# A change to a kernel

A Trainium2 kernel in raw Bass. Each change is traced through the code before it is run; then its result is given, and at the end why.

## The inputs

From the reference program:

~~~python
D_MODEL = 1024
BATCH = 1
SEQ = 1024
DEPTH = 1
DEC_BATCH = 8
DEC_SEQ = 1
PAST_LEN = 2048
PAGE_SIZE = 128
N_HEADS = 8
HEAD_DIM = 64
ATTN_WIDTH = N_HEADS * HEAD_DIM
IDX_HEADS = 4
IDX_DIM = 64
TOPK_MAX = 256
QUERY_BLOCK = 128
ROPE_THETA = 500000.0
ROPE_FRACTION = 4
CHUNK = 128
GMLP_GROUPS = 4
GMLP_WIDTH = D_MODEL // 2
N_GROUPS = 4
EXPERTS_PER_GROUP = 8
EXPERT_DIM = D_MODEL // 4
TOP_K_IN_GROUP = 2
LN_EPS = 1e-5
DEEPNORM_ALPHA = (2 * DEPTH) ** 0.25
DEEPNORM_BETA = (8 * DEPTH) ** -0.25
NEG_INF = -1e30
kernel_name = 'hybrid_dsa_gmlp_hmoe_decode_step'
~~~

The reference program's inputs, by name, type and shape:

~~~text
x_prompt: float32 [1, 1024, 1024]
x_sample: float32 [8, 1, 1024]
cache_k: float32 [160, 128, 8, 64]
cache_v: float32 [160, 128, 8, 64]
cache_kidx: float32 [160, 128, 64]
page_table: int32 [8, 16]
w_in: float32 [1024, 4932]
gate_bias: float32 [2, 1024]
ln_v_g: float32 [512]
ln_v_b: float32 [512]
w_spatial: float32 [4, 128, 128]
b_spatial: float32 [4, 128]
w_branch_a: float32 [512, 1024]
w_branch_b: float32 [512, 1024]
w_o: float32 [1024, 1024]
ln1_g: float32 [1024]
ln1_b: float32 [1024]
w_router_group: float32 [1024, 4]
b_router_group: float32 [4]
w_router_expert: float32 [4, 1024, 8]
b_router_expert: float32 [4, 8]
w_expert_gate: float32 [4, 8, 1024, 256]
w_expert_up: float32 [4, 8, 1024, 256]
w_expert_down: float32 [4, 8, 256, 1024]
ln2_g: float32 [1024]
ln2_b: float32 [1024]
~~~

## The kernel

This version passes the check below. Parts that the changes do not touch are left out, as marked.

~~~python
import math
from contextlib import ExitStack
import numpy as np
import concourse.bass as bass
from concourse import mybir
F32 = mybir.dt.float32
BF16 = mybir.dt.bfloat16
I32 = mybir.dt.int32
U32 = mybir.dt.uint32
ALU = mybir.AluOpType
ACT = mybir.ActivationFunctionType
AX = mybir.AxisListType
P = 128
D = 1024
KC = D // P
SEQ = 1024
N_SAMPLE = 8
NT = SEQ // P
# ... lines 19 to 22 left out
AW = HEADS * HD
# ... lines 24 to 44 left out
    def __call__(self, ins, wait=True):
# ... lines 46 to 51 left out
def project_and_score(nc, ins, outs, keep, scratch):
    BH = N_SAMPLE * IDX_HEADS
    PAIRS = N_SAMPLE // 2
    FEW = 32
    with nc.cleanup_on_exit(), ExitStack() as ctx:
        def sb(name, shape, dt=F32):
            return ctx.enter_context(nc.sbuf_tensor(name, shape, dt))
        def sem(name):
            return nc.alloc_semaphore(name)
        ident, wi, score, score_s, x_all, early = (keep[n] for n in ("ident", "wi", "score", "score_s", "x_all", "early"))
# ... lines 62 to 82 left out
        ps = keep["ps_mixer"]
        TURN, DOT = 2, 4
        FEW_BANK, WI_BANK = 6, 7
        cols = [(0, AW), (AW, 2 * AW), (IDX0, W_QKVI), (2 * AW, 3 * AW)]
        FIRST_BANKS = (0, 1, 4, 5)
        w_in = [sem(f"w_in{k}") for k in range(KC)]
        x_in = [sem(f"x_in{t}") for t in range(NT)]
# ... lines 90 to 94 left out
        acc_full = sem("acc_full")
        acc_read = sem("acc_read")
# ... lines 97 to 108 left out
        few_read = sem("few_score_read")
        dots = sem("dots")
        rectified = sem("rectified")
        summed = sem("heads_summed")
        few_uv_full = sem("few_uv_full")
# ... lines 114 to 127 stand in the diff
                return N_PAIRS * len(PAIR_SLOTS) + 4 * (t - FIRST_SINGLE) + what
            return (t - 1) // 2 * len(PAIR_SLOTS) + PAIR_SLOTS.index(what)
        def act_reads(n):
            per_slot = PAIR_ACT_READS * N_PAIRS + (1, 1, 2, 1) * (NT - FIRST_SINGLE)
            return AFTER_FEW + 5 + sum(per_slot[:n + 1])
        def dve_reads(n):
            return sum((PAIR_DVE_READS * N_PAIRS)[:n + 1])
        def filled(n):
            return 1 + 4 + n + 1
        def qi_slot(t):
            return slot(t, 2) if t >= FIRST_SINGLE else slot(t, "qi_a" if t % 2 else "qi_b")
        def v_read(t):
            if t == 0:
                return AFTER_FEW + 5
            return act_reads(slot(t, 3) if t >= FIRST_SINGLE else slot(t, "v_a" if t % 2 else "v_b"))
        sums = keep["score_all"][:, 0:2 * HALF * AW].rearrange("p (n k c) -> p n k c", n=2, c=AW)
        wq, wk = (w[:, :, n * AW:(n + 1) * AW] for n in range(2))
        t1, t2, t3 = sums[:, 0], sums[:, 1], wk[:, 0:HALF]
        t4 = relus[:].rearrange("p (k c) -> p k c", c=AW)
        s1, s2, s3 = (qT[:, :, t * P:(t + 1) * P] for t in (5, 6, 7))
        s4, u3, p1 = (kT[:, :, t * P:(t + 1) * P] for t in (5, 6, 7))
        def by_four(rows):
            return rows.rearrange("p (n q) -> p n q", q=P)
        def chunk_no(t, c):
            return 1 + 3 * t + c
        block = ctx.enter_context(nc.Block())
# ... lines 154 to 170 left out
        def _(sp):
            def load_x(t):
                sp.dma_start(x_all[:, :, t * P:(t + 1) * P], ins["x_tiles"][t]).then_inc(x_in[t], 16)
            sp.dma_start(x_few[:], ins["x_few"]).then_inc(few_in, 16)
            sp.dma_start(w[:, 0, 0:2 * AW], ins["w_qkvi"][0, :, 0:2 * AW]).then_inc(w_first_in, 16)
            sp.dma_start(x_all[:, 0, 0:P], ins["x_tiles"][0, :, 0, :]).then_inc(x_first_in, 16)
            for k in range(KC):
                c0 = 0 if k else 2 * AW
                sp.dma_start(w[:, k, c0:], ins["w_qkvi"][k, :, c0:]).then_inc(w_in[k], 16)
                if k == 0:
                    sp.dma_start(x_all[:, 1:, 0:P], ins["x_tiles"][0, :, 1:, :]).then_inc(x_in[0], 16)
# ... lines 182 to 188 left out
            sp.dma_start(x_all[:, :, SEQ:], ins["x_tiles"][NT, :, :, 0:N_SAMPLE]).then_inc(rest_in, 16)
# ... lines 190 to 196 left out
            for t in range(NT):
# ... lines 198 to 201 left out
                if t == NT - 1:
                    sp.wait_ge(acc_full, filled(slot(NT - 1, 3)))
# ... lines 204 to 208 left out
                sp.wait_ge(acc_read, v_read(t))
# ... lines 210 to 225 left out
        def _(pe):
            def first_tiles():
                def first_few(k, bs):
                    for b in bs:
                        c0, c1 = cols[b]
                        mm = nc.tensor.matmul(ps[b * FEW:(b + 1) * FEW, FEW_BANK, 0:c1 - c0], x_few[:, k, :], w[:, k, c0:c1],
                                              start=(k == 0), stop=(k == KC - 1))
                    if k == KC - 1:
                        mm.then_inc(acc_full, 1)
                def first_rows(k, bs):
                    for b in bs:
                        c0, c1 = cols[b]
                        mm = nc.tensor.matmul(ps[:, FIRST_BANKS[b], 0:c1 - c0], x_all[:, k, 0:P], w[:, k, c0:c1],
                                              start=(k == 0), stop=(k == KC - 1))
                        if k == KC - 1:
                            mm.then_inc(acc_full, 1)
# ... lines 242 to 249 left out
                pe.wait_ge(x_in[0], 16)
                for k in range(1, KC):
                    pe.wait_ge(w_in[k], 16)
                    first_few(k, range(4))
                    first_rows(k, range(4))
                for k in range(KC):
                    mm = nc.tensor.matmul(ps[0:N_SAMPLE, WI_BANK, 0:IDX_HEADS], x_few[:, k, 0:N_SAMPLE],
                                          w[:, k, W_QKVI - IDX_HEADS:W_QKVI], start=(k == 0), stop=(k == KC - 1))
                mm.then_inc(picked, 1)
            def wait_for_bank(n):
# ... lines 260 to 269 stand in the diff
            def multiply(n, left, right):
                wait_for_bank(n)
                for k in range(HALF):
                    mm = nc.tensor.matmul(ps[:, n % 2, :], left[:, k, :], right[:, k, :],
                                          start=(k == 0), stop=(k == HALF - 1))
                mm.then_inc(acc_full, 1)
            def make_pair(a):
                q = a // 2
                x_a, x_b = (x_all[:, :, t * P:(t + 1) * P] for t in (a, a + 1))
                pe.wait_ge(x_in[a], 16)
                make(a, 2, slot(a, "qi_a"))
                if a == 1:
                    turn_few()
                turn(a - 1)
# ... lines 284 to 299 stand in the diff
                multiply(slot(a, "p7"), s3, t3)
# ... lines 301 to 314 stand in the diff
                for n in range(AW // P):
                    mm = nc.tensor.transpose(ps[:, TURN, n * P:(n + 1) * P], zs[:, n * P:(n + 1) * P], ident[:])
                mm.then_inc(turned_full, 1)
            def turn(t):
                pe.wait_ge(roped, t + 2)
                for c, heads in enumerate((range(2 * HEADS, ROPE_HEADS + 1, 2), range(0, HEADS, 2), range(HEADS, 2 * HEADS, 2))):
                    no = chunk_no(t, c)
                    if no >= 2:
                        pe.wait_ge(turned_read, no - 1)
                    for n, h in enumerate(heads):
                        mm = nc.tensor.transpose(ps[:, TURN + no % 2, n * P:(n + 1) * P],
                                                 z[t % 2][:, h * HD:(h + 2) * HD], ident[:])
                    mm.then_inc(turned_full, 1)
            def pick():
                pe.wait_ge(turned_read, 1)
                pe.wait_ge(acc_read, AFTER_FEW + 4)
# ... lines 331 to 339 left out
            def few_dot(i):
                if i == 0:
                    pe.wait_ge(diag_ready, 4)
                    pe.wait_ge(acc_read, AFTER_FEW + 5)
                pe.wait_ge(lower_in[i % 2], 16 * PAGES * (i // 2 + 1))
                pe.wait_ge(upper_in[i % 2], 16 * PAGES * (i // 2 + 1))
                for c in range(QUARTERS):
                    mm = nc.tensor.matmul(ps[c * BH:(c + 1) * BH, DOT, :], qi_diag[:, i * BH:(i + 1) * BH],
                                          kidx[i % 2][:, c * 512:(c + 1) * 512], start=(i == 0), stop=(i == PAIRS - 1))
                mm.then_inc(few_dots, 1)
# ... lines 350 to 354 left out
            def few_score(c):
                pe.wait_ge(few_rectified, 2)
                if c < QUARTERS:
                    mine = slice(c * BH, (c + 1) * BH)
                    nc.tensor.matmul(ps[0:N_SAMPLE, DOT + c, :], wi_diag[mine, :], relu_s[mine, :],
                                     start=True, stop=True).then_inc(few_scored, 1)
                else:
                    nc.tensor.matmul(ps[0:N_SAMPLE, DOT, 0:1], wi_diag[0:BH, :], relu_own,
                                     start=True, stop=True).then_inc(few_scored, 1)
            def score_dots(n):
                t, p = units[n]
                pe.wait_ge(turned_read, chunk_no(t, 0) + 1)
                pe.wait_ge(rectified, 2 * n)
                if n == 0:
                    pe.wait_ge(few_read, 5)
                width = (t + 1) * P
                for c in range(0, width, 512):
                    c1 = min(width, c + 512)
                    for e in range(2):
                        mm = nc.tensor.matmul(ps[:, DOT + 2 * e + c // 512, 0:c1 - c],
                                              qki[e * HD:(e + 1) * HD, p, t * P:(t + 1) * P],
                                              qki[e * HD:(e + 1) * HD, 2, c:c1], start=True, stop=True)
                        if c1 == width:
                            mm.then_inc(dots, 1)
            def make_few_uv(ks):
                for k in ks:
                    if k == 0:
                        pe.wait_ge(early_in, 16 * KC // 2)
                        pe.wait_ge(acc_read, act_reads(slot(NT - 1, 2)))
# ... lines 384 to 386 left out
                        mm = nc.tensor.matmul(ps[g * FEW:g * FEW + N_SAMPLE, FEW_UV_BANK, 0:QUARTER], x_few[:, k, 0:N_SAMPLE],
                                              w_uv(k)[:, g * QUARTER:(g + 1) * QUARTER], start=(k == 0), stop=(k == KC - 1))
                if ks[-1] == KC - 1:
                    mm.then_inc(few_uv_full, 1)
# ... lines 391 to 411 stand in the diff
                score_dots(n)
                make_few_uv(range(KC // 2, KC - 2) if n < len(units) - 1 else range(KC - 2, KC))
            pe.wait_ge(acc_read, act_reads(slot(NT - 1, 3)))
            for k in range(KC // 2):
                nc.tensor.matmul(ps[:, V_BANK, :], x_all[:, k, 0:P], w_uv(k)[:, GW:2 * GW], start=(k == 0), stop=False)
        @block.scalar
        def _(act):
            def read_first():
                act.wait_ge(acc_full, 1)
                act.wait_ge(few_cleared, 1)
                wide = W_QKVI - IDX0
                nc.scalar.copy(zs[:, 0:wide], ps[:, FEW_BANK, 0:wide]).then_inc(acc_read, 1)
                for rows in (slice(0, 2 * FEW), slice(3 * FEW, 4 * FEW)):
                    nc.scalar.copy(zs[rows, wide:], ps[rows, FEW_BANK, wide:AW]).then_inc(acc_read, 1)
                act.wait_ge(picked, 1)
                nc.scalar.mul(wi[0:N_SAMPLE, TILES - 1, :], ps[0:N_SAMPLE, WI_BANK, 0:IDX_HEADS],
                              HD ** -0.5 * IDX_HEADS ** -0.5).then_inc(acc_read, 1)
            def wait_for_rows(t):
                if t == 1:
                    act.wait_ge(few_out, 64)
                    act.wait_ge(turned_full, 1)
                else:
                    act.wait_ge(stored[t % 2], 48 * (t // 2))
            def read(t, g, n=None):
                bank = FIRST_BANKS[g] if t == 0 else n % 2
                act.wait_ge(acc_full, 1 + g + 1 if t == 0 else filled(n))
                if g < 2:
                    nc.scalar.copy(z[t % 2][:, g * AW:(g + 1) * AW], ps[:, bank, :]).then_inc(acc_read, 1)
                elif g == 2:
                    nc.scalar.copy(z[t % 2][:, 2 * AW:ROPE_HEADS * HD],
                                   ps[:, bank, 0:W_QKVI - IDX0 - IDX_HEADS]).then_inc(acc_read, 1)
                    nc.scalar.mul(wi[:, t, :], ps[:, bank, W_QKVI - IDX0 - IDX_HEADS:W_QKVI - IDX0],
                                  HD ** -0.5 * IDX_HEADS ** -0.5).then_inc(acc_read, 1)
                else:
                    nc.scalar.copy(vb[t % 2][:], ps[:, bank, :]).then_inc(acc_read, 1)
            def read_pair(a):
                wait_for_rows(a)
                read(a, 2, slot(a, "qi_a"))
                read(a, 3, slot(a, "v_a"))
                n = slot(a, "p1")
                act.wait_ge(acc_full, filled(n))
                if a > 1:
                    act.wait_ge(blended, dve_reads(slot(a - 2, "p2")))
                nc.scalar.copy(p1, by_four(ps[:, n % 2, :])).then_inc(acc_read, 1)
                if a == 3:
                    act.wait_ge(few_dots, PAIRS)
# ... lines 458 to 466 stand in the diff
                    u = 2 * n + e
                    act.wait_ge(dots, u + 1)
                    if n >= 1:
                        act.wait_ge(summed, u - 1)
                    banks = ps[:, DOT + 2 * e:DOT + 2 * e + 2, :].rearrange("p b c -> p (b c)")
                    nc.scalar.activation(relu[e][:, 0:width], banks[:, 0:width], ACT.Relu).then_inc(rectified, 1)
            def read_score(c, n):
                act.wait_ge(few_scored, n)
                bank, width = (DOT + c, 512) if c < 4 else (DOT, 1)
                nc.scalar.copy(score_s[:, c * 512:c * 512 + width], ps[0:N_SAMPLE, bank, 0:width]).then_inc(few_read, 1)
            act.wait_ge(table_in, 16)
            load_pages(act, 0, 1)
            read_first()
            for g in range(4):
# ... lines 481 to 497 stand in the diff
        @block.vector
        def _(dve):
            step = Chain(dve, dve_step)
            def rotate(rows, heads, t):
# ... lines 502 to 509 left out
                step(nc.vector.tensor_tensor(x1, part[0], part[1], ALU.subtract), wait=False)
                step(nc.vector.tensor_tensor(x2, part[2], part[3], ALU.add))
            def rotate_few():
                dve.wait_ge(acc_read, 3)
# ... lines 514 to 517 left out
            def rotate_tile(t):
                if t == 0:
                    dve.wait_ge(acc_read, AFTER_FEW + 3)
                else:
                    dve.wait_ge(acc_read, act_reads(qi_slot(t)) - 1)
                if 1 <= t < FIRST_SINGLE:
                    dve.wait_ge(blended, dve_reads(slot(t, "p3")))
                zt = z[t % 2]
                rotate(slice(0, P), zt[:, 0:ROPE_HEADS * HD].rearrange("p (h d) -> p h d", d=HD), t)
                nc.vector.tensor_copy(zt[:, ROPE_HEADS * HD:ZW], zt[:, (ROPE_HEADS - 1) * HD:ROPE_HEADS * HD]).then_inc(roped, 1)
# ... lines 528 to 532 left out
            def read_turned(t):
                for c, (to, n) in enumerate(((qki, 3), (qT, 4), (kT, 4))):
                    no = chunk_no(t, c)
                    dve.wait_ge(turned_full, no + 1)
                    nc.vector.tensor_copy(to[:, :, t * P:(t + 1) * P],
                                          ps[:, TURN + no % 2, 0:n * P].rearrange("p (n q) -> p n q", q=P)).then_inc(turned_read, 1)
            def make_diagonals():
                dve.wait_ge(picked, 2)
                for odd, q0 in enumerate((0, HD)):
# ... lines 542 to 547 left out
                dve.wait_ge(acc_read, AFTER_FEW)
# ... lines 549 to 555 left out
            def sum_heads(n):
                t, p = units[n]
                dve.wait_ge(acc_read, act_reads(qi_slot(t)))
                s = score[t][:]
                for e in range(2):
                    u = 2 * n + e
                    r, weight = relu[e][:, 0:(t + 1) * P], wi[:, t, 2 * p + e:2 * p + e + 1]
                    dve.wait_ge(rectified, u + 1)
                    if p == 0 and e == 0:
                        last = nc.vector.tensor_scalar(s, r, weight, None, ALU.mult)
                    else:
                        dve.wait_ge(summed, u)
                        last = nc.vector.scalar_tensor_tensor(s, r, weight, s, ALU.mult, ALU.add)
                    last.then_inc(summed, 1)
                if p == 1:
                    dve.wait_ge(summed, 2 * n + 2)
                    step(nc.vector.tensor_tensor(s[:, t * P:], s[:, t * P:], cap[:], ALU.min), wait=False)
            def sum_weights(k):
                dve.wait_ge(w_in[k + HALF], 16)
                nc.vector.tensor_tensor(t1[:, k], wk[:, k], wq[:, k], ALU.subtract).then_inc(weight_sums, 1)
                dve.wait_ge(weight_sums, 3 * k + 1)
                nc.vector.tensor_tensor(t2[:, k], wk[:, k + HALF], t1[:, k], ALU.subtract).then_inc(weight_sums, 1)
                dve.wait_ge(weight_sums, 3 * k + 2)
                nc.vector.tensor_tensor(t4[:, k], t2[:, k], wq[:, k + HALF], ALU.subtract).then_inc(weight_sums, 1)
            def sum_rows(a):
                q = a // 2
                low_a, high_a = (x_all[:, n * HALF:(n + 1) * HALF, a * P:(a + 1) * P] for n in range(2))
                low_b, high_b = (x_all[:, n * HALF:(n + 1) * HALF, (a + 1) * P:(a + 2) * P] for n in range(2))
                dve.wait_ge(x_in[a], 16)
                dve.wait_ge(x_in[a + 1], 16)
                nc.vector.tensor_tensor(s1, low_b, high_b, ALU.add).then_inc(row_sums, 1)
                dve.wait_ge(row_sums, 4 * q + 1)
                nc.vector.tensor_tensor(s2, s1, low_a, ALU.subtract).then_inc(row_sums, 1)
                nc.vector.tensor_tensor(s3, low_a, low_b, ALU.subtract).then_inc(row_sums, 1)
                dve.wait_ge(row_sums, 4 * q + 2)
                nc.vector.tensor_tensor(s4, high_a, s2, ALU.subtract).then_inc(row_sums, 1)
            def blend(a):
                (q_a, k_a), (q_b, k_b) = ([by_four(z[t % 2][:, n * AW:(n + 1) * AW]) for n in range(2)] for t in (a, a + 1))
                n = slot(a, "p6")
                dve.wait_ge(acc_full, filled(n))
                dve.wait_ge(acc_read, act_reads(slot(a, "p1")))
                nc.vector.tensor_tensor(k_a, by_four(ps[:, n % 2, :]), p1, ALU.add).then_inc(blended, 1)
                n = slot(a, "p2")
                dve.wait_ge(acc_full, filled(n))
                nc.vector.tensor_tensor(q_a, by_four(ps[:, n % 2, :]), p1, ALU.add).then_inc(blended, 1)
                n = slot(a, "p7")
# ... lines 602 to 608 stand in the diff
                dve.wait_ge(stored[(a + 1) % 2], 48 * ((a + 1) // 2))
                dve.wait_ge(blended, dve_reads(n) - 2)
                nc.vector.tensor_tensor(k_b, by_four(ps[:, n % 2, :]), u3, ALU.add).then_inc(blended, 1)
                nc.vector.tensor_tensor(k_a, by_four(ps[:, n % 2, :]), k_a, ALU.add).then_inc(blended, 1)
                n = slot(a, "p4")
                dve.wait_ge(acc_full, filled(n))
                nc.vector.tensor_tensor(q_b, u3, by_four(ps[:, n % 2, :]), ALU.subtract).then_inc(blended, 1)
                n = slot(a, "p3")
                dve.wait_ge(acc_full, filled(n))
                dve.wait_ge(blended, dve_reads(n) - 2)
                nc.vector.tensor_tensor(k_a, by_four(ps[:, n % 2, :]), k_a, ALU.add).then_inc(blended, 1)
            nc.vector.memset(zs, 0.0).then_inc(few_cleared, 1)
            step(nc.vector.memset(qi_diag[:], 0.0))
            for k in range(HALF):
                sum_weights(k)
# ... lines 624 to 653 stand in the diff
def wait_alone(eng, sem, value, idle):
    eng.wait_ge(sem, value)
    eng.sem_inc(idle, 1)
def staggered(eng, n, stages, par=2, loop=True):
# ... lines 658 to 672 left out
PIECES = [(n * PIECE, PIECE) for n in range(3)]
FIRST_PIECE, FIRST_BANK = 1, 3
FIRST_LOGITS = (4, 2)
def choose_keys_and_gate(nc, ins, outs, keep, scratch):
    with nc.cleanup_on_exit(), ExitStack() as ctx:
        def sb(name, shape, dt=F32):
            return ctx.enter_context(nc.sbuf_tensor(name, shape, dt))
# ... lines 680 to 682 left out
        x_all, front, w_uv = keep["x_all"], keep["front"], keep["w_uv"]
# ... lines 684 to 723 left out
        ps = keep["ps_mixer"]
# ... lines 725 to 794 left out
        def _(pe):
# ... lines 796 to 816 left out
            def turn(i):
                n = P if i else N_SAMPLE
                pe.wait_ge(gated, i + 1)
                if i >= 1:
                    pe.wait_ge(gm_read, i)
                for g in range(GROUPS):
                    mm = nc.tensor.transpose(ps[:, TURN, g * P:g * P + n], u[i % 2][0:n, g * P:(g + 1) * P], ident[0:n, 0:n])
                mm.then_inc(gm_turned, 1)
# ... lines 825 to 839 left out
            def make_gates(i, ahead=None):
                for j in range(2):
                    pe.wait_ge(w_gate_in[j], i * 16 + 16)
                    for p, (c0, n) in enumerate(PIECES):
                        at = j * 3 + p
                        for which in products(at):
# ... lines 846 to 849 left out
                            right = x_all if which < 2 else gmT
# ... lines 851 to 887 left out
        def _(act):
            act.sem_inc(gates_read, 6)
            def read_few():
                for g, to in enumerate((u[0], u[0], vb[0], vb[0])):
                    c = slice(g % 2 * QUARTER, (g % 2 + 1) * QUARTER)
                    nc.scalar.copy(to[0:N_SAMPLE, c], ps[g * FEW:g * FEW + N_SAMPLE, FEW_UV_BANK, 0:QUARTER]).then_inc(few_step, 1)
# ... lines 894 to 902 left out
            def read_uv(i):
# ... lines 904 to 907 left out
                nc.scalar.copy(u[j][:], ps[:, U[t % 2], :]).then_inc(uv_read, 1)
# ... lines 909 to 936 left out
            def read_turned(i):
                act.wait_ge(gm_turned, i + 1)
                n, at = (P, (i - 1) * P) if i else (N_SAMPLE, SEQ)
                nc.scalar.copy(gmT[:, :, at:at + n],
                               ps[:, TURN, :].rearrange("p (g q) -> p g q", q=P)[:, :, 0:n]).then_inc(gm_read, 1)
# ... lines 942 to 999 left out
        def _(dve):
# ... lines 1001 to 1012 left out
            for tile in (bound, number):
                step(V.memset(tile[:], 0), wait=(tile is number))
# ... lines 1015 to 1078 left out
def attend(nc, ins, outs, keep, scratch):
    SCALE = HD ** -0.5
    PAIRS = HEADS // 2
    Q_AHEAD = 4
    n_qh = N_SAMPLE * HEADS
    with nc.cleanup_on_exit(), ExitStack() as ctx:
        def sb(name, shape, dt=F32):
            return ctx.enter_context(nc.sbuf_tensor(name, shape, dt))
# ... lines 1087 to 1108 left out
        ps = keep["ps"]
# ... lines 1110 to 1129 left out
        units = [(t, hp) for t in order for hp in range(PAIRS)]
# ... lines 1131 to 1140 left out
        def bank_of(n, e):
            return (FIRST_LOGITS, (0, OUT))[n][e] if n < 2 else 2 * e
# ... lines 1143 to 1168 left out
        def _(pool):
# ... lines 1170 to 1177 left out
            def wait_for_turn():
# ... lines 1179 to 1181 left out
                if i >= FIRST_GATHERS and (i - FIRST_GATHERS) % 2 == 0:
                    n = (i - FIRST_GATHERS) // 2
                    wait_copied(pool, chunk_of[n, 1, units[n][0] // 4 * 4])
# ... lines 1185 to 1202 left out
        def _(pe):
            def make_logits(n):
# ... lines 1205 to 1208 left out
                for c in range(0, width, 512):
                    c1 = min(width, c + 512)
# ... lines 1211 to 1302 left out
            c0, width = PIECES[FIRST_PIECE]
# ... lines 1304 to 1317 left out
        def _(act):
            for s in range(LAST):
# ... lines 1320 to 1335 left out
                if s == COPY_AT:
                    for g in range(2):
                        act.wait_ge(s_out, g + 1)
                        nc.scalar.copy(product[g][:], ps[:, 1 + 2 * g, :]).then_inc(s_copied, 1)
                if s >= 2 and units[s - 2][1] == PAIRS - 1:
# ... lines 1341 to 1344 left out
                    nc.scalar.copy(shares[:], ps[:, SHARE, :]).then_inc(shares_in, 1)
        @block.vector
        def _(dve):
# ... lines 1348 to 1392 left out
            for s in range(LAST):
                if s < N:
                    t, hp = units[s]
# ... lines 1396 to 1398 left out
                    for e in range(2):
                        b0 = bank_of(s, e)
# ... lines 1401 to 1405 left out
                        if s >= 2:
                            dve.wait_ge(turned, chunk_of[s - 2, e, units[s - 2][0] // 4 * 4] + 1)
# ... lines 1408 to 1411 left out
                if 1 <= s <= N and units[s - 1][1] == PAIRS - 1:
                    t = units[s - 1][0]
                    dve.wait_ge(exped, 2 * s)
                    nc.vector.reciprocal(total[t % 2][:], total[t % 2][:]).then_inc(inverted, 1)
                if 0 <= s - 1 < N:
                    copy_chunk(dve, nc.vector.tensor_copy, "dve", s - 1, 0)
                    if units[s - 1][0] >= 4:
# ... lines 1419 to 1429 left out
                if s >= 2 and units[s - 2][1] == PAIRS - 1:
                    share_out(units[s - 2][0])
# ... lines 1432 to 1440 left out
PARTS = (((0, 32, 0), (32, 64, 0), (64, 96, 0), (96, 128, 1)), ((0, 64, 1), (64, 128, 2)),
         ((0, 32, 2), (32, 64, 3), (64, 96, 3), (96, 128, 3)))
SLOTS = TOK * N_EXPERTS
NOWHERE = float(1 << 20)
# ... lines 1445 to 1451 stand in the diff
            return nc.alloc_semaphore(name)
        ident, attnT, logits = keep["ident"], keep["attnT"], keep["router_logits"]
        best_g, best1, best2 = (keep["best"][:, n, :] for n in range(3))
# ... lines 1455 to 1471 left out
        def gates_under(t):
            return EARLY_UNITS - 1 if t == TILES - 1 else min(EARLY_UNITS + ((t + 1) * D - 1) // PIECE, len(units) - 1)
# ... lines 1474 to 1489 left out
        earlier = sb("earlier", [P, P])
# ... lines 1491 to 1499 left out
        both = [free[4 + n].bitcast(BF16)[:, 0:N_EXPERTS] for n in range(2)]
        after = FREE + 10 * N_EXPERTS + 2 * ROUTER
# ... lines 1502 to 1507 left out
        slot = [sb(f"slot{j}", [P, 2]) for j in range(2)]
        slot_out = sb("slot_out", [P, 2, TILES], U32)
        ps = keep["ps"]
# ... lines 1511 to 1513 left out
        x_in = [sem(f"x_rows_in{t}") for t in range(TILES)]
# ... lines 1515 to 1539 left out
        units = [(blk, p) for p in (FIRST_PIECE, 0, 2) for blk in range(KC)]
# ... lines 1541 to 1559 left out
        def _(sp):
# ... lines 1561 to 1568 left out
            for n, (blk, p) in enumerate(units):
                c0, width = PIECES[p]
                sp.dma_start(mergedT[:, blk, c0:c0 + width], scratch["merged_b"][blk, :, c0:c0 + width]).then_inc(gates_in[n], 16)
# ... lines 1572 to 1575 left out
            for i, t in enumerate(tiles):
# ... lines 1577 to 1579 left out
                sp.dma_start(h[:, t, :], ins["x_rows"][t]).then_inc(x_in[i], 16)
            for j in range(W_AHEAD):
                if j == W_AHEAD - 1:
                    sp.wait_ge(merged, 2 * len(units))
# ... lines 1584 to 1631 left out
        def _(pe):
            for n, (blk, p) in enumerate(units):
                c0, width = PIECES[p]
# ... lines 1635 to 1667 left out
            def turn(i):
                t = tiles[i]
                for c in range(2):
                    pe.wait_ge(added, 4 + 2 * i - 1 + c)
                    if i >= 1:
                        pe.wait_ge(hT_read, 2 * (i - 1) + c + 1)
                    for k in range(4):
                        b = c * 4 + k
                        mm = nc.tensor.transpose(ps[:, TURNED[c], k * P:(k + 1) * P], h[:, t, b * P:(b + 1) * P], ident[:])
                    mm.then_inc(h_turned, 1)
# ... lines 1678 to 1704 left out
            pe.wait_ge(merged, 2 * len(units))
# ... lines 1706 to 1748 left out
        def _(act):
            for n, (blk, p) in enumerate(units):
                c0, width = PIECES[p]
                act.dma_start(h_flat[:, gate_at(n):gate_at(n) + width], scratch["gate_a"][blk, :, c0:c0 + width]).then_inc(gates_in[n], 16)
            for t in range(TILES):
# ... lines 1754 to 1762 left out
                nc.scalar.copy(lgT, ps[0:LG_ROWS, ROUTED, 0:P]).then_inc(lgT_read, 1)
# ... lines 1764 to 1772 left out
        def _(dve):
# ... lines 1774 to 1782 left out
            for n, (blk, p) in enumerate(units):
                c0, width = PIECES[p]
# ... lines 1785 to 1871 left out
            def add_few():
                t = tiles[0]
                dve.wait_ge(projected, 1)
                dve.wait_ge(x_in[0], 16)
# ... lines 1876 to 1884 left out
            def add(i, c):
                dve.wait_ge(projected, 2 * i + c)
                dve.wait_ge(x_in[i], 16)
# ... lines 1888 to 1929 left out
            V.tensor_tensor(e4, logits[:, :, 0:N_GROUPS], best_g.unsqueeze(2).to_broadcast([P, TILES, N_GROUPS]),
                            ALU.subtract).then_inc(exp_ready, 1)
            V.tensor_tensor(e2, best2, best1, ALU.subtract).then_inc(exp_ready, 1)
# ... lines 1933 to 1956 left out
class Experts:
    def __init__(self, nc, ins, outs, keep, scratch, chunk, loaded, tag, sb, ps):
# ... lines 1959 to 2046 left out
        def tensor(pe):
# ... lines 2048 to 2061 left out
            def turn_rows(e, jw):
# ... lines 2063 to 2066 left out
                for c, read in enumerate((rowsT_act, rowsT_dve)):
                    pe.wait_ge(read, e + 1)
# ... lines 2069 to 2079 left out
            def make_result(e, jw):
# ... lines 2081 to 2083 left out
                for c, read in enumerate((down_act, down_dve)):
                    pe.wait_ge(read, e + 1)
# ... lines 2086 to 2091 left out
            if loaded:
                last.tensor_swap(pe)
                for read in (down_act, down_dve):
                    pe.wait_ge(read, PACKS + 2)
# ... lines 2096 to 2108 left out
        def scalar(act):
# ... lines 2110 to 2118 left out
            def read_hidden(e, jw):
                j = jw % 2
                act.wait_ge(hid_turned, e + 1)
                nc.scalar.copy(hiddenT[j], ps[:, HT, 0:F].rearrange("p (k q) -> p k q", q=P)).then_inc(hidT_read, 1)
            def read_down(e, jw):
# ... lines 2124 to 2127 left out
                nc.scalar.copy(result[j][:, 0:512], ps[:, 4 + 2 * j, :]).then_inc(down_act, 1)
# ... lines 2129 to 2189 left out
class Finish:
    def __init__(self, nc, outs, keep, scratch, sb, tag, ps, z):
        HALF = P // 2
# ... lines 2193 to 2202 left out
        both = sb("f_both", [P, HALF])
# ... lines 2204 to 2294 left out
        def vector_spread(dve):
# ... lines 2296 to 2301 left out
            V.tensor_tensor(spread, both[:].unsqueeze(1).unsqueeze(1).to_broadcast([P, NT, 2, HALF]),
                            mover[:].unsqueeze(3).to_broadcast([P, NT, 2, HALF]), ALU.mult).then_inc(spread_ready, 1)
# ... lines 2304 to 2341 left out
def finish_again(nc, ins, outs, keep, scratch):
    with nc.cleanup_on_exit(), ExitStack() as ctx:
        def sb(name, shape, dt=F32):
            return ctx.enter_context(nc.sbuf_tensor(f"again_{name}", shape, dt))
        ps = keep["ps"]
# ... lines 2347 to 2351 left out
        def _(sp):
# ... lines 2353 to 2356 left out
            for which, name in enumerate(("ln1_g", "ln1_b")):
# ... lines 2358 to 2372 left out
        def _(dve):
# ... lines 2374 to 2376 left out
            for t in range(TILES):
                for which, op in enumerate((ALU.mult, ALU.add)):
# ... lines 2379 to 2388 left out
def build(nc, ins, outs, scratch):
    with ExitStack() as whole:
        def sb(name, shape, dt=F32, side="left", ctx=whole):
            return ctx.enter_context(nc.sbuf_tensor(name, shape, dt, side=side))
        keep = {"ident": sb("ident", [P, P])}
        keep["ps"] = keep["ps_mixer"] = whole.enter_context(nc.psum_tensor("ps", [P, 8, 512], F32))
        keep["first_logits"] = whole.enter_context(nc.semaphore("first_logits"))
        with ExitStack() as mixer:
            early = sb("early", [P, 2 * PAST], ctx=mixer)
            keep["early"], keep["v"] = early, early[:].rearrange("p (t n) -> p t n", n=AW)
            for name, shape, dt in (("wi", [P, TILES, IDX_HEADS], F32), ("own_taken", [1, N_SAMPLE], F32),
                                    ("rows", [P, 2 * N_SAMPLE], U32), ("qT", [P, AW // P, SEQ + N_SAMPLE], F32),
                                    ("kT", [P, AW // P, SEQ + N_SAMPLE], F32)):
                keep[name] = sb(name, shape, dt, ctx=mixer)
            score_at = [sum((n + 1) * P for n in range(TOPK // P, t)) for t in range(NT + 1)]
            keep["score_all"] = sb("score_all", [P, score_at[NT]], ctx=mixer)
            keep["score"] = [None] * (TOPK // P) + [keep["score_all"][:, score_at[t]:score_at[t + 1]]
                                                    for t in range(TOPK // P, NT)]
            keep["score_s"] = sb("score_s", [N_SAMPLE, PAST + 1], ctx=mixer)
            with nc.sbuf_tensor("x_all", [P, KC, SEQ + N_SAMPLE], F32, side="right") as keep["x_all"], \
                    nc.sbuf_tensor("front", [P, KC * W_QKVI], F32) as front:
                keep["front"] = front
                keep["w_uv_in"] = [whole.enter_context(nc.semaphore(f"w_uv_in{k}")) for k in range(KC)]
# ... lines 2412 to 2415 left out
                keep["made_out"] = [whole.enter_context(nc.semaphore(f"made_out{j}")) for j in range(2)]
                project_and_score(nc, ins, outs, keep, scratch)
                choose_keys_and_gate(nc, ins, outs, keep, scratch)
            keep["attnT"] = sb("attnT", [P, AW // P, SEQ + N_SAMPLE], side="right")
            keep["w_a"] = sb("w_a", [P, AW // P, D], side="right")
            attend(nc, ins, outs, keep, scratch)
        keep["gates"] = sb("gates", [P, 3 * 2 * PIECE])
        keep["w_gate_up"] = [sb(f"w_gate_up{j}", [P, KC, 2 * F], side="right") for j in range(W_AHEAD - 1)]
        keep["w_gate_up"].append(keep["w_a"][:].rearrange("p a n -> p (a n)").rearrange("p (k n) -> p k n", k=KC))
        keep["w_down"] = [sb(f"w_down{j}", [P, F // P, D], side="right") for j in range(W_AHEAD - 1)]
        keep["w_down"].append(keep["gates"][:, 0:F // P * D].rearrange("p (k n) -> p k n", n=D))
        keep["w_gu_in"], keep["w_dn_in"] = ([whole.enter_context(nc.semaphore(f"{n}_expert{j}")) for j in range(W_BUFS)]
# ... lines 2428 to 2434 left out
        keep["rows_in"] = [whole.enter_context(nc.semaphore(f"e_rows_in{j}")) for j in range(2)]
# ... lines 2436 to 2438 left out
        keep["w_down"].append(spent[:, KC * 2 * F:KC * 2 * F + F // P * D].rearrange("p (k n) -> p k n", n=D))
        keep["ln2"] = [keep["w_o"][:, 7, :], spent[:, KC * 2 * F + F // P * D:KC * 2 * F + F // P * D + D]]
        keep["minus_half2"] = sb("minus_half2", [P, 1])
# ... lines 2442 to 2450 stand in the diff
        wait_for_y(nc.sync, keep, "first")
def layout(inp):
    x = np.zeros((TOK, D), np.float32)
    x[:SEQ] = inp["x_prompt"][0]
# ... lines 2455 to 2531 left out
~~~

## The check

Each version is built for the chip and then run in the instruction-level simulator with its race detector on. The run must end, and the outputs must be finite and agree with the reference within bounds. A version can fail by a data race, a semaphore race, a deadlock, NaN or inf, wrong values, a read of memory that it has not written, or a refusal by the build. The simulator fills memory that was never written with NaN and refuses most reads of bytes that still belong to an earlier tile.

## Change 1, to the kernel above

~~~diff
--- before.py
+++ after.py
@@ -114,14 +114,12 @@
         blended = sem("blended")
         weight_sums, row_sums = sem("weight_sums"), sem("row_sums")
         units = [(t, p) for t in range(TOPK // P, NT) for p in range(IDX_HEADS // 2)]
-        unit_at = {(5 + (n + 2) // 4, (n + 2) % 4): n for n in range(len(units) - 2)}
-        SCORE, LAST_SCORE = (5, 0), (5, 1)
         AFTER_FEW = 4
         HALF = KC // 2
         PAIR_SLOTS = ("qi_a", "v_a", "p1", "p6", "p2", "p7", "p5", "p4", "p3", "qi_b", "v_b")
         PAIR_ACT_READS = (2, 1, 1, 0, 0, 0, 0, 0, 0, 2, 1)
         PAIR_DVE_READS = (0, 0, 0, 1, 1, 1, 2, 1, 1, 0, 0)
-        FIRST_SINGLE = 5
+        FIRST_SINGLE = 7
         N_PAIRS = FIRST_SINGLE // 2
         def slot(t, what):
             if t >= FIRST_SINGLE:
@@ -260,10 +258,12 @@
                 pe.wait_ge(acc_read, act_reads(n - 2) if n >= 2 else AFTER_FEW + 1 + n)
                 if n >= 2 and dve_reads(n - 2):
                     pe.wait_ge(blended, dve_reads(n - 2))
-            def make(t, g, n):
+            def make(t, g, n, unit=None):
                 wait_for_bank(n)
                 c0, c1 = cols[g]
                 for k in range(KC):
+                    if k == HALF and unit is not None:
+                        score_dots(unit)
                     mm = nc.tensor.matmul(ps[:, n % 2, 0:c1 - c0], x_all[:, k, t * P:(t + 1) * P], w[:, k, c0:c1],
                                           start=(k == 0), stop=(k == KC - 1))
                 mm.then_inc(acc_full, 1)
@@ -284,16 +284,22 @@
                 make(a, 3, slot(a, "v_a"))
                 if a == 1:
                     pick()
-                else:
+                if a == 3:
                     few_dot(2)
                 multiply(slot(a, "p1"), x_a[:, 0:HALF], wq[:, 0:HALF])
                 if a == 1:
                     turn_wi()
+                if a == 5:
+                    for c in (4, 1, 2, 3):
+                        few_score(c)
                 pe.wait_ge(weight_sums, 3 * HALF)
                 pe.wait_ge(row_sums, 4 * q + 2)
                 multiply(slot(a, "p6"), s2, t2)
                 if a == 1:
                     few_dot(0)
+                if a == 5:
+                    pe.wait_ge(few_read, 1)
+                    few_score(0)
                 multiply(slot(a, "p2"), x_a[:, HALF:KC], wq[:, HALF:KC])
                 pe.wait_ge(weight_sums, 3 * HALF + 1)
                 pe.wait_ge(row_sums, 4 * q + 3)
@@ -301,14 +307,19 @@
                 multiply(slot(a, "p5"), s1, t1)
                 pe.wait_ge(x_in[a + 1], 16)
                 multiply(slot(a, "p4"), x_b[:, HALF:KC], t4)
-                few_dot(1 if a == 1 else 3)
+                if a < 5:
+                    few_dot(1 if a == 1 else 3)
                 pe.wait_ge(row_sums, 4 * q + 4)
                 multiply(slot(a, "p3"), s4, wk[:, HALF:KC])
                 if a == 3:
                     own_dot()
                 make(a + 1, 2, slot(a + 1, "qi_b"))
-                make(a + 1, 3, slot(a + 1, "v_b"))
+                if a == 5:
+                    score_dots(0)
+                make(a + 1, 3, slot(a + 1, "v_b"), unit=1 if a == 5 else None)
                 turn(a)
+                if a == 5:
+                    score_dots(2)
             def turn_few():
                 pe.wait_ge(const_in, 48)
                 pe.wait_ge(roped, 1)
@@ -391,21 +402,19 @@
             first_tiles()
             make_pair(1)
             make_pair(3)
+            make_pair(5)
+            t = NT - 1
             pe.wait_ge(weight_sums, 3 * HALF + 2)
-            for t in range(FIRST_SINGLE, NT):
-                pe.wait_ge(x_in[t], 16)
-                for g in range(4):
-                    make(t, g, slot(t, g))
-                    if g == 0:
-                        turn(t - 1)
-                    if (t, g) == SCORE:
-                        for c in (4, 1, 2, 3):
-                            few_score(c)
-                    if (t, g) == LAST_SCORE:
-                        pe.wait_ge(few_read, 1)
-                        few_score(0)
-                    if (t, g) in unit_at:
-                        score_dots(unit_at[t, g])
+            pe.wait_ge(x_in[t], 16)
+            make(t, 0, slot(t, 0), unit=3)
+            turn(t - 1)
+            score_dots(4)
+            make(t, 1, slot(t, 1), unit=5)
+            score_dots(6)
+            make(t, 2, slot(t, 2))
+            score_dots(7)
+            make(t, 3, slot(t, 3), unit=8)
+            score_dots(9)
             make_few_uv(range(0, KC // 2))
             turn(NT - 1)
             for n in range(len(units) - 2, len(units)):
@@ -458,9 +467,18 @@
                     nc.scalar.activation(relu_s, ps[:, DOT, :], ACT.Relu).then_inc(few_rectified, 1)
                     act.wait_ge(few_dots, PAIRS + 1)
                     nc.scalar.activation(relu_own, ps[0:BH, DOT + 1, 0:1], ACT.Relu).then_inc(few_rectified, 1)
+                if a == 5:
+                    for n, c in enumerate((4, 1, 2, 3)):
+                        read_score(c, n + 1)
+                    read_score(0, 5)
                 wait_for_rows(a + 1)
                 read(a + 1, 2, slot(a + 1, "qi_b"))
+                if a == 5:
+                    rectify(0)
+                    rectify(1)
                 read(a + 1, 3, slot(a + 1, "v_b"))
+                if a == 5:
+                    rectify(2)
             def rectify(n):
                 width = (units[n][0] + 1) * P
                 for e in range(2):
@@ -481,17 +499,20 @@
                 read(0, g)
             read_pair(1)
             read_pair(3)
-            for t in range(FIRST_SINGLE, NT):
-                wait_for_rows(t)
-                for g in range(4):
-                    read(t, g, slot(t, g))
-                    if (t, g) == SCORE:
-                        for n, c in enumerate((4, 1, 2, 3)):
-                            read_score(c, n + 1)
-                    if (t, g) == LAST_SCORE:
-                        read_score(0, 5)
-                    if (t, g) in unit_at:
-                        rectify(unit_at[t, g])
+            read_pair(5)
+            t = NT - 1
+            wait_for_rows(t)
+            rectify(3)
+            read(t, 0, slot(t, 0))
+            rectify(4)
+            rectify(5)
+            read(t, 1, slot(t, 1))
+            rectify(6)
+            read(t, 2, slot(t, 2))
+            rectify(7)
+            rectify(8)
+            read(t, 3, slot(t, 3))
+            rectify(9)
             for n in range(len(units) - 2, len(units)):
                 rectify(n)
             act.wait_ge(few_uv_full, 1)
@@ -602,7 +623,7 @@
                 dve.wait_ge(acc_full, filled(n))
                 dve.wait_ge(blended, dve_reads(slot(a, "p6")))
                 nc.vector.tensor_tensor(u3, by_four(ps[:, n % 2, :]), k_a, ALU.add).then_inc(blended, 1)
-                if a == 3:
+                if a + 2 == FIRST_SINGLE:
                     nc.vector.tensor_tensor(t3, wk[:, HALF:KC], t3, ALU.subtract).then_inc(weight_sums, 1)
                 n = slot(a, "p5")
                 dve.wait_ge(acc_full, filled(n))
@@ -624,30 +645,34 @@
             dve.wait_ge(const_in, 48)
             rotate_few()
             rotate_tile(0)
-            sum_rows(1)
-            dve.wait_ge(acc_full, 1 + 4)
-            nc.vector.tensor_tensor(t3, wk[:, HALF:KC], t3, ALU.subtract).then_inc(weight_sums, 1)
             for a in range(1, FIRST_SINGLE, 2):
                 if a == 1:
                     read_few_turned()
                 read_turned(a - 1)
                 if a == 1:
+                    sum_rows(a)
+                    dve.wait_ge(acc_full, 1 + 4)
+                    nc.vector.tensor_tensor(t3, wk[:, HALF:KC], t3, ALU.subtract).then_inc(weight_sums, 1)
                     make_diagonals()
                     read_wi()
                 blend(a)
                 rotate_tile(a)
+                if a == 5:
+                    sum_heads(0)
                 rotate_tile(a + 1)
                 if a + 2 < FIRST_SINGLE:
                     sum_rows(a + 2)
+                if a == 5:
+                    sum_heads(1)
                 read_turned(a)
-            for t in range(FIRST_SINGLE, NT):
-                for g in range(4):
-                    if g == 0:
-                        read_turned(t - 1)
-                    if g == 3:
-                        rotate_tile(t)
-                    if (t, g) in unit_at:
-                        sum_heads(unit_at[t, g])
+            sum_heads(2)
+            sum_heads(3)
+            read_turned(NT - 2)
+            for n in range(4, 8):
+                sum_heads(n)
+            rotate_tile(NT - 1)
+            for n in range(8, 10):
+                sum_heads(n)
             read_turned(NT - 1)
             for n in range(len(units) - 2, len(units)):
                 sum_heads(n)
@@ -1445,7 +1470,7 @@
 ROUTER = N_GROUPS + N_EXPERTS
 LG_ROWS = P // 2 + ROUTER
 def merge_route_and_experts(nc, ins, outs, keep, scratch):
-    with nc.cleanup_on_exit(), ExitStack() as ctx:
+    with ExitStack() as ctx:
         def sb(name, shape, dt=F32):
             return ctx.enter_context(nc.sbuf_tensor(name, shape, dt))
         def sem(name):
@@ -2442,9 +2467,12 @@
         for tag in ("first", "again"):
             keep[f"{tag}_y_out"] = whole.enter_context(nc.semaphore(f"{tag}_y_out"))
         keep["f_const_in"] = whole.enter_context(nc.semaphore("f_const_in"))
+        spent_semaphores = ExitStack()
+        spent_semaphores.enter_context(nc.cleanup_on_exit())
         merge_route_and_experts(nc, ins, outs, keep, scratch)
         longest = nc.values_load(keep["most"][:], min_val=0, max_val=TOK)
         with nc.If(longest > SHARE):
+            spent_semaphores.close()
             with nc.Fori(1, (longest + (SHARE - 1)) // SHARE) as chunk:
                 experts_again(nc, ins, outs, keep, scratch, chunk)
             finish_again(nc, ins, outs, keep, scratch)
~~~

### Trace

**Step 1. Inventory, in diff order.**
- Header: `FIRST_SINGLE` goes from 5 to 7, so `N_PAIRS` goes from 2 to 3. This changes `slot`, `act_reads` and `dve_reads`. `unit_at`, `SCORE` and `LAST_SCORE` go.
- `make`: a new `unit` runs `score_dots` halfway through a group. It touches bank n % 2 and banks 4 to 7.
- `make_pair`: `few_score` and units 0, 1, 2 enter for a == 5. The `few_dot` calls are restricted.
- TensorE tail: `make_pair(5)`, then tile 7 with units 3 to 9.
- ScalarE: `read_score` and `rectify(0..2)` in `read_pair(5)`, then `rectify(3..9)` around tile 7.
- `blend`: the restore of `t3` happens at a == 5.
- VectorE: `sum_rows(1)` and the first `t3` subtraction move later. `sum_heads` is placed by hand.
- `merge_route_and_experts`: its `cleanup_on_exit` moves out to `spent_semaphores`.
- `build`: that stack is closed only inside the `If`.

**Step 2. Slot numbers.** Pair 5 is slots 22 to 32: qi_a 22, v_a 23, p1 24, p6 25, p2 26, p7 27, p5 28, p4 29, p3 30, qi_b 31, v_b 32. Tile 7 is 33, 34, 35, 36, in banks 1, 0, 1, 0. Before the change tile 7 was 22 + 4·2 + g = 30, 31, 32, 33, in banks 0, 1, 0, 1. The parity of the last tile has flipped, so anything that takes bank 0 or 1 afterwards by a constant has to be checked (step 8).

**Step 3. Does the moved `sum_rows(1)` deadlock?** TensorE in `make_pair(1)` does `make(1, 2)`, `turn_few`, `turn(0)`, `make(1, 3)`, `pick`, p1 and `turn_wi`, and only then waits for `row_sums`. VectorE now does `read_few_turned` and `read_turned(0)` first, which need only `turn_few` and `turn(0)`. `sum_rows` and `t3` still precede `make_diagonals`. There is no cycle.

**Step 4. Are the aliased buffers free?** `s1` and `s4` are tile 5 of `qT` and `kT`. `read_turned(5)` overwrites them after `turn(5)`, which TensorE issues after p5 and p3; matmuls finish in program order. `sum_rows(5)` follows `rotate_tile(3)`, whose wait on `dve_reads(slot(t, "p3"))` covers pair 3's products. `t4` lies in `relus`: `rectify(0)` waits for `dots` 1, raised by a matmul after p4. `t1` covers `score_all` columns 0 to 2047 and `sum_heads(0)` writes 0 to 383, after `rectified` 1 and so after p5. The second `t3` subtraction waits for pair 5's p7, and TensorE waits for 3·HALF + 2 before tile 7. These hold.

**Step 5. First score units by hand.** `few_score(4, 1, 2, 3)` needs `few_rectified` 2 from `read_pair(3)`. ScalarE reads p1 and then `read_score(4, 1)`, giving `few_read` 1, so `few_score(0)` can go. `score_dots(0)` needs `turned_read` 8 and `few_read` 5, both available. `rectify(0)` follows `read(6, 2)`. Inside slot 32, `score_dots(1)` wants `rectified` 2, which that gives. `rectify(1)` wants `summed` 1 and 2; `sum_heads(0)` precedes `rotate_tile(6)`. In `turn(5)` chunk 18 wants `turned_read` 17, from `read_turned(5)` after `sum_heads(1)`, whose dots are already issued. The open group in bank 0 does not share a bank with units in 4 to 7, so no `first_mm` clears its bits.

**Step 6. Middle and last units.** `make(7, 0, unit=3)` needs `rectified` 6 from `rectify(2)`, which comes before `rectify(3)`. Chunk 21 in `turn(6)` needs `turned_read` 20, after `sum_heads(3)`, whose dots came inside slot 33. Unit 5 needs `rectified` 10, from `rectify(4)`. Slot 35 needs the read of slot 33, done before `rectify(4)`. Unit 8 needs `turned_read` 20 and `rectified` 16. `rectify(8)` needs `summed` 15 and 16, from `sum_heads(7)`. `rotate_tile(7)` needs slot 35's first read, done before `rectify(7)`. Unit 9 needs `rectified` 18. The chain advances throughout.

**Step 7. Row buffers.** `wait_for_rows(7)` wants `stored[1]` at 144, that is tiles 1, 3 and 5. `turn(5)` precedes slot 33, so `z[1]` is not overwritten before it is turned. Tile 6 over tile 4 in `z[0]` is covered by `turn(4)` at the start of pair 5.

**Step 8. Which bank does the few rows' gated product use?** `make_few_uv` starts right after `score_dots(9)`, with `pe.wait_ge(acc_read, act_reads(slot(NT - 1, 2)))`, and writes `FEW_UV_BANK`. Its definition is left out, but `read_few` in another function uses the same name, where the local `slot` is out of reach. The accumulation stays open across `turn(NT - 1)`, which uses banks 2 and 3, and across units 10 and 11, which are 1024 columns wide and fill banks 4 to 7. That leaves bank 0 or 1. In the passing version the wait released slot 32, bank 0, while the read of slot 33 in bank 1 was not covered. So the constant is 0, and `V_BANK`, used after the wait on slot 3, is 1.

**Step 9. The new order on bank 0.** Tile 7's value rows are now slot 36, bank 0. ScalarE reads them in `read(t, 3, slot(t, 3))`, after `rectify(8)`. TensorE's last waits before `make_few_uv` are `rectified` 18, which only shows that `rectify(8)` ended, and `acc_read` up to slot 35, bank 1. Neither includes the copy from bank 0 into `vb[1]`. The wait on `early_in` concerns a DMA. Lines 384 to 386 are left out; a further wait there cannot be seen. On the printed lines the first `start=True` matmul into bank 0 is unordered with ScalarE's read of the same bank. It writes partitions g·32 to g·32 + 7, columns 0 to QUARTER, which the copy reads too. The PSUM page of the Trainium skill names a TensorE write and a ScalarE read of one bank and quadrant at once as a collision. Depending on timing, V rows would also be overwritten.

**Step 10. The later `V_BANK` writer.** It waits for `act_reads(slot(NT - 1, 3))`, which covers all reads of both banks. It is safe.

**Step 11. The semaphore clean-up.** When `longest > SHARE` is false, the clears are skipped and nothing afterwards reuses those semaphores in the printed lines. When true, `close()` runs before `Fori`. How the builder orders that clear is not shown; no fault is visible.

**Step 12. Weighing.** The waits advance without a cycle. The one fault is the flipped parity: the few rows' product goes into the bank that still holds tile 7's value rows, with no wait between. The race detector should report that PSUM access before any value comparison. The remaining doubt is the hidden bank constant and the three hidden lines. The forecast is a data race.

Verdict before the run: it fails with a data race (chance of passing: 17 in 100).

### Result

The version failed with a data race.

~~~text
PsumBankConflict: PSUM bank conflict (core 0): Activation READ(ps) and the earlier PE WRITE(ps) both use PSUM bank 0, partitions 0-31, and nothing orders them: the earlier instruction is PE instruction #436 and engine Activation is only synchronized with PE instructions through #427.
Prior Instruction I-997 :  PE Matmult out=[dt.float32@ps_set:[[4096, 8], [1, 256]]] in=[dt.float32@early_set+1024:[[4096, 128], [1, 256]], dt.float32@x_few_set+32:[[256, 128], [1, 8]]] start_tensor_calc=False stop_tensor_calc=False tile_size=(128, 32) tile_position=(0, 0) 
Current Instruction I-1235 : ACT TensorCopy wait:S[acc_full]>=42 out=[dt.float32@v_rows1_set:[[512, 128], [1, 512]]] in=[dt.float32@ps_set:[[4096, 128], [1, 512]]]  update:S[acc_read]++1
~~~

## Trying a fix

Step 9 found it: `acc_full` 42 is `filled(36)`, the read of tile 7's value rows, and PE #436 writes the few rows' product into bank 0. Here `make_few_uv` can wait for slot 36's read; the bank constants are unprinted.

~~~diff
--- before.py
+++ after.py
@@ -392,5 +392,5 @@
                     if k == 0:
                         pe.wait_ge(early_in, 16 * KC // 2)
-                        pe.wait_ge(acc_read, act_reads(slot(NT - 1, 2)))
+                        pe.wait_ge(acc_read, act_reads(slot(NT - 1, 3)))
                     if k >= KC // 2:
                         pe.wait_ge(w_uv_in[k], 16)
~~~

The larger count includes the copy out of bank 0, so the first product matmul follows it. No cycle arises: that copy needs only slot 36 and `rectify(8)`, whose dots and sums are issued before `make_few_uv`. The later `V_BANK` wait has the same count and stays satisfied. What remains is a fault after this point, in left-out lines or in the moved semaphore clean-up; a pass is more likely. Chance of passing: 79 in 100.

The patched version passed the check.

The pass confirms that the raised count orders the first product matmul after the copy out of bank 0, and that the wait closes no cycle, and the check found no second fault behind it; the patched version was not run on a chip. It is a cure: the copy is the one read still open on that bank. The overlap of the few rows' product with that copy is given up; the rest of the change stays.

## Why change 1 failed

The rule comes from the PSUM page of the Trainium skill: a TensorE write and a ScalarE read of one bank and quadrant must be ordered. Before the change the wait on tile 7's third group released bank 0 itself, and its value rows lay in bank 1. On a chip that overlap raises `PSUM_COLLISION` and spoils reads, and an earlier write replaces value rows before they are copied; not run.

The trace in hindsight. Step 9 decided it, on the parity found in steps 2 and 8; it named the bank, the slot, both instructions and the missing wait.

Step 8 inferred bank 0 for `FEW_UV_BANK` with its definition left out, and step 9 left open whether lines 384 to 386 hold a further wait. The message settles both: bank 0, and no ordering. Step 10 judged the wait before `V_BANK` sufficient, and the passing run agrees; the patch gives `make_few_uv` that same count. Step 11 rested on unseen builder behaviour; the patched version keeps that part of the change, so the check does not object to it.

To carry over. When a change alters how many slots a rotation of banks has used, recompute which bank each of the last slots takes. For each later user that names a bank by a constant, check that its wait covers the last read of that bank.
